# A change to a kernel

A Trainium2 kernel in Tile for eight cores. Each change is traced through the code before it is run; then its result is given, and at the end why.

## The inputs

From the reference program:

~~~python
D_MODEL = 1024
BATCH = 1
SEQ = 256
DEPTH = 1
N_HEADS = 8
HEAD_DIM = 128
ATTN_WIDTH = N_HEADS * HEAD_DIM
CONV_WIDTH = 1024
CONV_K = 3
MOBA_BLOCK = 256
MOBA_TOPK = 3
Q_CHUNK = 8
N_BUCKETS = 32
MAX_DISTANCE = 128
EPS = 1e-6
IN_WIDTHS = (ATTN_WIDTH, ATTN_WIDTH, ATTN_WIDTH, ATTN_WIDTH,
             CONV_WIDTH, CONV_WIDTH, CONV_WIDTH, CONV_WIDTH,
             D_MODEL, D_MODEL)
IN_COLS = sum(IN_WIDTHS)
IN_OFFSETS = tuple(int(o) for o in np.cumsum(IN_WIDTHS)[:-1])
kernel_name = "moba_shortconv_gated_hybrid_layer"
_drawn_inputs = setup_float32
def setup_float32(seed: int = 0) -> dict:
    key = jax.random.key(0)
    ks = jax.random.split(key, 13)
    nrm = jax.random.normal
    f32 = jnp.float32
    return {
        "x": nrm(ks[0], (BATCH, SEQ, D_MODEL), f32),
        "c": nrm(ks[1], (BATCH, D_MODEL), f32),
        "norm_g": 1.0 + 0.05 * nrm(ks[2], (DEPTH, D_MODEL), f32),
        "w_ada": 0.5 * D_MODEL ** -0.5 * nrm(ks[3], (DEPTH, D_MODEL, 3 * D_MODEL), f32),
        "b_ada": 0.1 * nrm(ks[4], (DEPTH, 3 * D_MODEL), f32),
        "w_in": D_MODEL ** -0.5 * nrm(ks[5], (DEPTH, D_MODEL, IN_COLS), f32),
        "conv_w": CONV_K ** -0.5 * nrm(ks[6], (DEPTH, CONV_K, CONV_WIDTH), f32),
        "w_o_attn": ATTN_WIDTH ** -0.5 * nrm(ks[7], (DEPTH, ATTN_WIDTH, D_MODEL), f32),
        "w_o_conv": CONV_WIDTH ** -0.5 * nrm(ks[8], (DEPTH, CONV_WIDTH, D_MODEL), f32),
        "w_out": D_MODEL ** -0.5 * nrm(ks[9], (DEPTH, D_MODEL, D_MODEL), f32),
        "rel_bias": 0.5 * nrm(ks[10], (N_BUCKETS, N_HEADS), f32),
        "final_g": 1.0 + 0.05 * nrm(ks[11], (D_MODEL,), f32),
    }
def setup_float32(seed=0):
    import zlib
    import numpy as np
    out = dict(_drawn_inputs(seed))
    spreads = {}
    factors = {'norm_g': 3.329, 'rel_bias': 4.818}
    for name, (base, spread) in spreads.items():
        noise = np.random.default_rng([zlib.crc32(name.encode()), seed]).standard_normal(out[name].shape)
        drawn = base * np.exp(spread * noise) if base else spread * noise
        out[name] = __import__('jax').numpy.asarray(drawn.astype(out[name].dtype))
    for name, factor in factors.items():
        out[name] = (out[name] * factor).astype(out[name].dtype)
    return out
def setup_inputs():
    return {k: jnp.asarray(v).astype(jnp.bfloat16) for k, v in setup_float32(0).items()}
~~~

## The kernel

This version passes the check below.

~~~python
import math
import ml_dtypes
import numpy as np
from concourse import bass, mybir
BF = mybir.dt.bfloat16
F32 = mybir.dt.float32
ALU = mybir.AluOpType
ACT = mybir.ActivationFunctionType
AX = mybir.AxisListType
MESH = ("core_a", "core_b", "hbm")
PAIR = ("core_a", "core_b")
MASK = -1.0e30
def input_shard_spec():
    return {
        "c": (None, MESH),
        "w_ada": (None, MESH, None),
        "conv_w": (None, None, PAIR),
        "w_o_attn": (None, PAIR, None),
        "w_o_conv": (None, PAIR, None),
        "w_out": (None, None, MESH),
        "rel_bias": (None, PAIR),
        "final_g": (MESH,),
    }
def _buckets(n):
    n = np.asarray(n)
    nf = np.maximum(n, 1).astype(np.float32)
    large = 16 + (np.log(nf / np.float32(16)) / np.float32(math.log(8.0)) * np.float32(16)).astype(np.int32)
    return np.where(n < 16, n, np.minimum(large, 31))
def _bucket_table():
    t = np.zeros((33, 384), np.float32)
    for j in range(384):
        if j <= 255:
            t[int(_buckets(255 - j)), j] = 1.0
        else:
            t[32, j] = MASK
    return t.astype(ml_dtypes.bfloat16)
def _role_table():
    t = np.zeros((2, 128, 4), np.float32)
    t[0, :, 0:3] = (1.0, 0.0, 128 ** -0.5)
    t[1, :, 0:3] = (0.0, 1.0, 1.0)
    t[1, 1:32, 3] = MASK
    t[1, 32, 3] = 1.0
    return t.reshape(256, 4)
def _after(tc, later, earlier, why):
    tc.add_manual_dep(
        later.ins,
        earlier.ins.name,
        mybir.DependencyInfo(mybir.DependencyClass.Sync, mybir.DependencyReason.DATA),
        reason=why,
    )
def kernel(tc, ins, outs):
    nc = tc.nc
    out = outs[0]
    V, S, G, T, SY = nc.vector, nc.scalar, nc.gpsimd, nc.tensor, nc.sync
    x, c, norm_g, w_ada, b_ada, w_in = (ins[k] for k in ("x", "c", "norm_g", "w_ada", "b_ada", "w_in"))
    conv_w, w_oa, w_oc, w_out = (ins[k] for k in ("conv_w", "w_o_attn", "w_o_conv", "w_out"))
    rel_bias, final_g = ins["rel_bias"], ins["final_g"]
    oh_d = nc.inline_tensor(_bucket_table(), name="oh_tab")
    role_d = nc.inline_tensor(_role_table(), name="role_tab")
    groups = [list(range(8))]
    with (
        tc.sbuf_pool(name="sb", bufs=1) as sb,
        tc.psum_pool(name="ps", bufs=1) as ps,
    ):
        def bank(shape, dt, name):
            return ps.tile(shape, dt, name=name, tag="bank", bufs=8)
        def tile(shape, dt, name):
            return sb.tile(shape, dt, name=name)
        modp = tile([128, 16], F32, "modp")
        mod_all = tile([128, 8, 16], F32, "mod_all")
        gatep = tile([128, 8], F32, "gatep")
        gate_all = tile([128, 8, 8], F32, "gate_all")
        g_own = [tile([128, 2, 128], BF, f"g_own{t}") for t in range(2)]
        yp = tile([128, 2, 8, 128], BF, "yp")
        y_all = [tile([128, 8, 128], BF, f"y_all{t}") for t in range(2)]
        m_own = [tile([128, 128], BF, f"m_own{t}") for t in range(2)]
        m_all = [tile([128, 8, 128], BF, f"m_all{t}") for t in range(2)]
        z_own = [tile([128, 65], F32, f"z_own{t}") for t in range(2)]
        z_all = [tile([128, 8, 65], F32, f"z_all{t}") for t in range(2)]
        shared = [t[:] for t in (mod_all, gate_all, *y_all, *m_all, *z_all)]
        with (
            tc.collective(replica_groups=groups, shared_outs=shared, sems=8) as cc,
            tc.manual_schedule(),
        ):
            def send(i, dst, src):
                cc.remote_dma_broadcast_einops(dst[:], src[:], remote_sem=cc.sems[i], repeat="R p f -> S p R f")
            def recv(i, dst):
                cc.wait_inc(cc.sems[i], 16, acquire=[dst[:]])
            S.preload_act_table_set("exp_and_others")
            warm = tile([128, 512], BF, "warm")
            V.memset(warm[:], 0.0)
            wada = tile([128, 3072], BF, "wada")
            xt = tile([128, 2, 1024], BF, "xt")
            x_v = x[0].rearrange("(t p) d -> p t d", p=128)
            SY.dma_start(out=wada[:, 0:1024], in_=w_ada[0][:, 0:1024])
            SY.dma_start(out=xt[:, 0, :], in_=x_v[:, 0, :])
            SY.dma_start(out=xt[:, 1, :], in_=x_v[:, 1, :])
            SY.dma_start(out=wada[:, 1024:2048], in_=w_ada[0][:, 1024:2048])
            ccol = tile([128, 1], BF, "ccol")
            S.dma_start(out=ccol[:], in_=c[0].unsqueeze(1))
            brow = tile([1, 3072], BF, "brow")
            S.dma_start(out=brow[:], in_=b_ada[:, :])
            ones = tile([128, 128], BF, "ones")
            V.memset(ones[:], 1.0)
            ident = tile([128, 128], BF, "ident")
            G.affine_select(
                out=ident[:], in_=ones[:], pattern=[[-1, 128]], compare_op=ALU.is_equal, fill=0.0,
                base=0, channel_multiplier=1,
            )
            rev = tile([128, 128], BF, "rev")
            G.affine_select(
                out=rev[:], in_=ones[:], pattern=[[1, 128]], compare_op=ALU.is_equal, fill=0.0,
                base=-127, channel_multiplier=1,
            )
            ngr = tile([8, 128], BF, "ngr")
            G.dma_start(out=ngr[:], in_=norm_g[0].rearrange("(k p) -> k p", p=128))
            oh = tile([33, 384], BF, "oh")
            G.dma_start(out=oh[:], in_=oh_d[:, :])
            rel = tile([33, 2], BF, "rel")
            V.memset(rel[:], 1.0)
            G.dma_start(out=rel[0:32, :], in_=rel_bias[:, :])
            pid = SY.partition_id()
            pida = S.partition_id()
            w_v = w_in[0].rearrange("(k p) n -> p k n", p=128)
            w4 = [None] * 4
            def load4(q, p, i):
                par = p & 1
                off = (par * 5120, par * 5120 + 1024, par * 2048 + 2048, par * 4096 + 3072)[i]
                w4[i] = tile([128, 8, 256], BF, f"w4_{i}")
                return q.dma_start(out=w4[i][:], in_=w_v[:, :, bass.ds(off + (p >> 1) * 256, 256)])
            role = tile([128, 4], F32, "role")
            S.dma_start(out=role[:], in_=role_d[bass.ds((pida & 1) * 128, 128), :])
            load4(S, pida, 0)
            eps = tile([128, 1], F32, "eps")
            V.memset(eps[:], 1e-6)
            mhalf = tile([128, 1], F32, "mhalf")
            V.memset(mhalf[:], -0.5)
            quart = tile([1, 1], BF, "quart")
            V.memset(quart[:], 0.25)
            u = [tile([128, 258], BF, f"u{h}") for h in range(2)]
            for h in range(2):
                G.memset(u[h][:, 0:2], 0.0)
            pidv = V.partition_id()
            pwarm = bank([128, 512], F32, "pwarm")
            def spin(src):
                T.matmul(pwarm[:, 0 : src.shape[-1]], lhsT=warm[:, 0:128], rhs=src, start=True, stop=True)
            for _ in range(8):
                spin(warm[:])
            th = tile([128, 1], F32, "th")
            S.activation(th[:], ccol[:], ACT.Tanh, scale=0.5)
            sc = tile([128, 1], BF, "sc")
            pm = bank([128, 16], F32, "pm")
            def cols(dst, lo, n):
                i0 = None
                for b in range(n):
                    o = lo + b * 128
                    i = T.matmul(dst[:, b : b + 1], lhsT=wada[:, o : o + 128], rhs=sc[:], start=False, stop=True, skip_group_check=True)
                    i0 = i0 or i
                return i0
            def bias(dst, lo, n):
                for b in range(n):
                    o = lo + b * 128
                    T.matmul(
                        dst[:, b : b + 1], lhsT=brow[:, o : o + 128], rhs=quart[:],
                        start=(b == 0), stop=False, skip_group_check=True,
                    )
            junk = tile([128, 512], BF, "junk")
            junk2 = tile([128, 512], BF, "junk2")
            ms = [[tile([128, 1], F32, f"ms{t}{i}") for i in range(2)] for t in range(2)]
            mt = [tile([128, 1], F32, f"mt{t}") for t in range(2)]
            rs = [tile([128, 1], F32, f"rs{t}") for t in range(2)]
            xh = [tile([128, 1024], BF, f"xh{t}") for t in range(2)]
            def stats(t):
                S.activation(junk[:], xt[:, t, 0:512], ACT.Square, scale=1.0 / 32.0, accum_out=ms[t][0][:])
                V.tensor_tensor_reduce(
                    out=junk2[:], in0=xt[:, t, 512:1024], in1=xt[:, t, 512:1024], scale=1.0 / 1024.0, scalar=1e-6,
                    op0=ALU.mult, op1=ALU.add, accum_out=ms[t][1][:],
                )
                V.tensor_tensor(out=mt[t][:], in0=ms[t][0][:], in1=ms[t][1][:], op=ALU.add)
                G.tensor_tensor(out=rs[t][:], in0=mt[t][:], in1=mhalf[:], op=ALU.pow)
            stats(0)
            V.scalar_tensor_tensor(out=sc[:], in0=th[:], scalar=1.0, in1=ccol[:], op0=ALU.add, op1=ALU.mult)
            bias(pm, 0, 16)
            cols(pm[:, 0:8], 0, 8)
            spin(warm[:, 0:384])
            cols(pm[:, 8:16], 1024, 8)
            png = bank([128, 8], BF, "png")
            T.transpose(png[:], ngr[:], ident[0:8, 0:8])
            spin(warm[:, 0:256])
            stats(1)
            relx = tile([33, 2], BF, "relx")
            S.activation(relx[:], rel[:], ACT.Identity, scale=role[0:33, 0:1], bias=role[0:33, 3:4])
            i_mod = V.tensor_scalar(out=modp[:], in0=pm[:], scalar1=0.5, scalar2=None, op0=ALU.mult)
            V.tensor_scalar(out=xh[0][:], in0=xt[:, 0, :], scalar1=rs[0][:], scalar2=None, op0=ALU.mult)
            ng = tile([128, 8], F32, "ng")
            V.tensor_copy(out=ng[:], in_=png[:])
            send(0, mod_all, modp)
            recv(0, mod_all)
            for i in range(2):
                hs = slice(i * 512, (i + 1) * 512)
                V.tensor_scalar(out=xh[1][:, hs], in0=xt[:, 1, hs], scalar1=rs[1][:], scalar2=None, op0=ALU.mult)
            px = [bank([128, 4, 256], BF, f"px{i}") for i in range(3)]
            where = {0: (0, 0), 2: (0, 1), 4: (0, 2), 6: (0, 3), 1: (1, 0), 3: (1, 1), 5: (1, 2), 7: (2, 0)}
            def flip(t, ks=(0, 2, 4, 6, 1, 3, 5, 7)):
                for k in ks:
                    b, i = where[k]
                    T.transpose(px[b][:, i, t * 128 : (t + 1) * 128], xh[t][:, k * 128 : (k + 1) * 128], ident[:])
            pe2 = bank([2, 384], F32, "pe2")
            T.matmul(pe2[:], lhsT=relx[:], rhs=oh[:], start=True, stop=True)
            erow = tile([2, 384], BF, "erow")
            S.copy(erow[:], pe2[:])
            flip(0)
            flip(1)
            _after(tc, load4(SY, pid, 1), i_mod, "keep the modulation exchange ahead of the weight stream")
            load4(SY, pid, 3)
            toep = tile([128, 2, 256], BF, "toep")
            for h in range(2):
                er = erow[h : h + 1, :]
                SY.dma_start(out=toep[:, h, :], in_=bass.AP(er.tensor, er.offset, [list(er.ap[0]), [1, 128], [1, 256]]))
            rows = tile([14, 128], BF, "rows")
            SY.dma_start(out=rows[0:6, :], in_=conv_w[0].rearrange("j (h p) -> (j h) p", p=128))
            SY.dma_start(out=rows[6:14, :], in_=b_ada[0][2048:3072].rearrange("(k p) -> k p", p=128))
            load4(SY, pid, 2)
            SY.dma_start(out=wada[:, 2048:3072], in_=w_ada[0][:, 2048:3072])
            wm = [tile([128, 8, 128], BF, f"wm{i}") for i in range(2)]
            def load_m(i):
                SY.dma_start(out=wm[i][:], in_=w_v[:, :, bass.ds(pid * 128 + 8192 + i * 1024, 128)])
            load_m(0)
            wo = tile([128, 2, 1024], BF, "wo")
            with tc.If((pid & 1) == 0) as cmp:
                SY.dma_start(out=wo[:], in_=w_oa[0].rearrange("(h p) n -> p h n", p=128))
            with cmp.Else():
                SY.dma_start(out=wo[:], in_=w_oc[0].rearrange("(h p) n -> p h n", p=128))
            load_m(1)
            wout = tile([128, 8, 128], BF, "wout")
            SY.dma_start(out=wout[:], in_=w_out[0].rearrange("(k p) n -> p k n", p=128))
            fg = tile([128, 128], BF, "fg")
            SY.dma_start(out=fg[:], in_=final_g[:].unsqueeze(0).to_broadcast([128, 128]))
            spin(warm[:])
            mods = tile([128, 16], F32, "mods")
            V.tensor_reduce(out=mods[:], in_=mod_all[:].rearrange("p r b -> p b r"), axis=AX.X, op=ALU.add)
            gs = tile([128, 8], F32, "gs")
            V.scalar_tensor_tensor(out=gs[:], in0=mods[:, 8:16], scalar=1.0, in1=ng[:], op0=ALU.add, op1=ALU.mult)
            hT = [tile([128, 256], BF, f"hT{k}") for k in range(8)]
            for k in range(8):
                b, i = where[k]
                src = px[b][:, i, :]
                if b != 1:
                    V.tensor_scalar(
                        out=hT[k][:], in0=src, scalar1=gs[:, k : k + 1], scalar2=mods[:, k : k + 1],
                        op0=ALU.mult, op1=ALU.add,
                    )
                else:
                    S.activation(hT[k][:], src, ACT.Identity, scale=gs[:, k : k + 1], bias=mods[:, k : k + 1])
            def proj(i, h, p=None, ks=range(8)):
                p = p or bank([128, 256], F32, f"pj{i}{h}")
                for k in ks:
                    T.matmul(
                        p[:], lhsT=w4[i][:, k, h * 128 : (h + 1) * 128], rhs=hT[k][:], start=(k == 0), stop=(k == 7)
                    )
                return p
            qT = [tile([128, 256], BF, f"qT{h}") for h in range(2)]
            kT = [tile([128, 256], BF, f"kT{h}") for h in range(2)]
            y0 = tile([128, 256], BF, "y0")
            pq = [bank([128, 256], F32, f"pq{h}") for h in range(2)]
            for k in range(8):
                for h in range(2):
                    proj(0, h, pq[h], (k,))
            for h in range(2):
                S.activation(qT[h][:], pq[h][:], ACT.Copy, scale=role[:, 2:3])
            p = proj(1, 0)
            prr = bank([128, 14], BF, "prr")
            T.transpose(prr[:], rows[:], ident[0:14, 0:14])
            V.tensor_copy(out=kT[0][:], in_=p[:])
            V.tensor_tensor(out=u[0][:, 2:258], in0=qT[0][:], in1=kT[0][:], op=ALU.mult)
            rt = tile([128, 14], F32, "rt")
            V.tensor_copy(out=rt[:], in_=prr[:])
            taps = tile([128, 6], F32, "taps")
            V.tensor_scalar(out=taps[:], in0=rt[:, 0:6], scalar1=role[:, 1:2], scalar2=None, op0=ALU.mult)
            dg = tile([128, 3, 128], BF, "dg")
            for j in range(3):
                G.tensor_scalar(
                    out=dg[:, j, :], in0=ident[:], scalar1=taps[:, 2 * j + 1 : 2 * j + 2], scalar2=None, op0=ALU.mult
                )
            S.activation(y0[:], u[0][:, 2:258], ACT.Identity, scale=taps[:, 4:5], bias=role[:, 0:1])
            p = proj(1, 1)
            V.tensor_copy(out=kT[1][:], in_=p[:])
            V.tensor_tensor(out=u[1][:, 2:258], in0=qT[1][:], in1=kT[1][:], op=ALU.mult)
            def tap(j):
                V.scalar_tensor_tensor(
                    out=y0[:], in0=u[0][:, j : j + 256], scalar=taps[:, 2 * j : 2 * j + 1], in1=y0[:],
                    op0=ALU.mult, op1=ALU.add,
                )
            tap(1)
            pg = [bank([128, 256], F32, f"pg{h}") for h in range(2)]
            proj(3, 0, pg[0], range(0, 4))
            nmax = [tile([128, 1], F32, f"nmax{j}") for j in range(4)]
            ssum = [tile([128, 2], F32, f"ssum{h}") for h in range(2)]
            dp = tile([128, 4, 128], BF, "dp")
            pp = [tile([128, 384], BF, f"pp{h}") for h in range(2)]
            seg = ((0, 128), (128, 384))
            for h in range(2):
                for t in range(2):
                    a, b = seg[t]
                    w = b - a
                    j = 2 * h + t
                    pl = bank([128, 256], F32, f"pl{j}")
                    T.matmul(pl[:, 0:w], lhsT=qT[h][:, t * 128 : (t + 1) * 128], rhs=kT[h][:, 0:w], start=True, stop=False)
                    T.matmul(pl[:, 0:w], lhsT=rev[:], rhs=toep[:, h, 256 - w : 256], start=False, stop=True)
                    V.tensor_reduce(out=nmax[j][:], in_=pl[:, 0:w], axis=AX.X, op=ALU.max, negate=True)
                    S.activation(
                        pp[h][:, a:b], pl[:, 0:w], ACT.Exp, bias=nmax[j][:], accum_out=ssum[h][:, t : t + 1]
                    )
            proj(3, 0, pg[0], range(4, 8))
            proj(3, 1, pg[1])
            tap(0)
            def norm(h):
                V.reciprocal(ssum[h][:], ssum[h][:])
                for t in range(2):
                    V.tensor_scalar(
                        out=dp[:, 2 * h + t, :], in0=ident[:], scalar1=ssum[h][:, t : t + 1], scalar2=None, op0=ALU.mult
                    )
            tg = [tile([128, 256], BF, f"tg{h}") for h in range(2)]
            sg = tile([128, 2, 256], BF, "sg")
            norm(0)
            for h in range(2):
                S.activation(tg[h][:], pg[h][:], ACT.Tanh, scale=0.5)
            norm(1)
            for h in range(2):
                V.scalar_tensor_tensor(out=sg[:, h, :], in0=tg[h][:], scalar=1.0, in1=pg[h][:], op0=ALU.add, op1=ALU.mult)
            V.tensor_tensor(out=sg[:, 0, :], in0=sg[:, 0, :], in1=y0[:], op=ALU.mult)
            vv = [tile([128, 256], BF, f"vv{t}") for t in range(2)]
            def values(t):
                pv = bank([128, 256], F32, f"pv{t}")
                for k in range(8):
                    T.matmul(
                        pv[:], lhsT=hT[k][:, t * 128 : (t + 1) * 128], rhs=w4[2][:, k, :], start=(k == 0), stop=(k == 7)
                    )
                S.copy(vv[t][:], pv[:])
            pT = [tile([128, 2, 128 * (t + 1)], BF, f"pT{t}") for t in range(2)]
            def weights(t):
                pt = bank([128, 2, 128 * (t + 1)], F32, f"pt{t}")
                for h in range(2):
                    for i in range(t + 1):
                        T.matmul(
                            pt[:, h, i * 128 : (i + 1) * 128], lhsT=pp[h][:, (t + i) * 128 : (t + i + 1) * 128],
                            rhs=dp[:, 2 * h + t, :], start=True, stop=True,
                        )
                S.copy(pT[t][:], pt[:])
            def mix(t):
                p = bank([128, 2, 128], F32, f"pa{t}")
                for h in range(2):
                    for i in range(t + 1):
                        T.matmul(
                            p[:, h, :], lhsT=vv[i][:, h * 128 : (h + 1) * 128], rhs=pT[t][:, h, i * 128 : (i + 1) * 128],
                            start=(i == 0), stop=(i == t),
                        )
                V.tensor_tensor(out=g_own[t][:], in0=p[:], in1=sg[:, :, t * 128 : (t + 1) * 128], op=ALU.mult)
            def project(t):
                for b in range(0, 8, 2):
                    p = bank([128, 2, 128], F32, f"yb{b}{t}")
                    for i in range(2):
                        for h in range(2):
                            T.matmul(
                                p[:, i, :], lhsT=wo[:, h, (b + i) * 128 : (b + i + 1) * 128], rhs=g_own[t][:, h, :],
                                start=(h == 0), stop=(h == 1),
                            )
                    if b % 4 == 0:
                        V.tensor_copy(out=yp[:, t, b : b + 2, :], in_=p[:])
                    else:
                        S.copy(yp[:, t, b : b + 2, :], p[:])
                cc.remote_dma_broadcast_einops(
                    y_all[t][:], yp[:, t], remote_sem=cc.sems[2 + t], rearrange="R p S f -> S p R f"
                )
            pmm = [None, None]
            tm = [tile([128, 2, 128], BF, f"tm{t}") for t in range(2)]
            def mproj(t, i, ks=range(8)):
                if pmm[t] is None:
                    pmm[t] = bank([128, 2, 128], F32, f"pmm{t}")
                for k in ks:
                    T.matmul(
                        pmm[t][:, i, :], lhsT=wm[i][:, k, :], rhs=hT[k][:, t * 128 : (t + 1) * 128],
                        start=(k == 0), stop=(k == 7),
                    )
            values(0)
            weights(0)
            weights(1)
            pc = bank([128, 256], F32, "pc")
            for j in range(3):
                T.matmul(pc[:], lhsT=dg[:, j, :], rhs=u[1][:, j : j + 256], start=(j == 0), stop=(j == 2))
            V.scalar_tensor_tensor(
                out=sg[:, 1, :], in0=pc[:], scalar=role[:, 0:1], in1=sg[:, 1, :], op0=ALU.add, op1=ALU.mult
            )
            mix(0)
            values(1)
            pgt = bank([128, 8], F32, "pgt")
            for b in range(8):
                o = 2048 + b * 128
                T.matmul(pgt[:, b : b + 1], lhsT=wada[:, o : o + 128], rhs=sc[:], start=True, stop=True)
            gb8 = tile([128, 8], F32, "gb8")
            V.tensor_scalar(out=gb8[:], in0=rt[:, 6:14], scalar1=0.25 * 0.125, scalar2=None, op0=ALU.mult)
            V.scalar_tensor_tensor(out=gatep[:], in0=pgt[:], scalar=0.125, in1=gb8[:], op0=ALU.mult, op1=ALU.add)
            send(1, gate_all, gatep)
            recv(1, gate_all)
            project(0)
            mix(1)
            mproj(0, 0)
            project(1)
            recv(2, y_all[0])
            recv(3, y_all[1])
            mproj(0, 1)
            S.activation(tm[0][:], pmm[0][:], ACT.Tanh, scale=0.5)
            xo = tile([128, 2, 128], BF, "xo")
            V.tensor_copy(out=xo[:], in_=xt[:, :, bass.ds(pidv * 128, 128)])
            def merge(t):
                py = bank([128, 2, 128], F32, f"py{t}")
                for o in range(2):
                    for j in range(4):
                        T.matmul(py[:, o, :], lhsT=ident[:], rhs=y_all[t][:, 2 * j + o, :], start=(j == 0), stop=(j == 3))
                mm = tile([128, 2, 128], BF, f"mm{t}")
                V.scalar_tensor_tensor(out=mm[:], in0=tm[t][:], scalar=1.0, in1=py[:], op0=ALU.add, op1=ALU.mult)
                V.tensor_tensor(out=m_own[t][:], in0=mm[:, 0, :], in1=mm[:, 1, :], op=ALU.add)
                send(4 + t, m_all[t], m_own[t])
            merge(0)
            mproj(1, 0)
            mproj(1, 1)
            i_tm = S.activation(tm[1][:], pmm[1][:], ACT.Tanh, scale=0.5)
            _after(tc, S.preload_act_table(ACT.Sqrt), i_tm, "table for the final norm")
            gcf = tile([128, 1], F32, "gcf")
            V.tensor_reduce(
                out=gcf[:], in_=gate_all[:].rearrange("p r b -> p b r")[:, bass.ds(pidv, 1), :], axis=AX.X, op=ALU.add
            )
            gcol = tile([128, 1], BF, "gcol")
            V.tensor_copy(out=gcol[:], in_=gcf[:])
            pgb = bank([128, 128], F32, "pgb")
            T.matmul(pgb[:], lhsT=gcol[:].to_broadcast([128, 128]), rhs=ident[:], start=True, stop=True)
            wog = tile([128, 8, 128], BF, "wog")
            gb = tile([128, 128], BF, "gb")
            V.tensor_copy(out=gb[:], in_=pgb[:])
            merge(1)
            for t in range(2):
                recv(4 + t, m_all[t])
            V.tensor_tensor(out=wog[:], in0=wout[:], in1=gb[:].unsqueeze(1).to_broadcast([128, 8, 128]), op=ALU.mult)
            for t in range(2):
                p = bank([128, 128], F32, f"pz{t}")
                T.matmul(p[:], lhsT=ident[:], rhs=xo[:, t, :], start=True, stop=False)
                for k in range(8):
                    T.matmul(p[:], lhsT=m_all[t][:, k, :], rhs=wog[:, k, :], start=False, stop=(k == 7))
                V.tensor_tensor(out=z_own[t][:].bitcast(BF)[:, 0:128], in0=p[:], in1=fg[:], op=ALU.mult)
                S.activation(junk[:, 0:128], p[:], ACT.Square, scale=1.0 / 32.0, accum_out=z_own[t][:, 64:65])
                send(6 + t, z_all[t], z_own[t])
            for t in range(2):
                recv(6 + t, z_all[t])
            out_v = out[0].rearrange("(t p) (r f) -> p t r f", p=128, f=128)
            fs = [tile([128, 1], F32, f"fs{t}") for t in range(2)]
            ob = [tile([128, 8, 128], BF, f"ob{t}") for t in range(2)]
            def scale_out(t):
                V.tensor_scalar(
                    out=ob[t][:], in0=z_all[t][:].bitcast(BF)[:, :, 0:128], scalar1=fs[t][:], scalar2=None, op0=ALU.mult
                )
                SY.dma_start(out=out_v[:, t], in_=ob[t][:])
            for t in range(2):
                V.tensor_reduce(out=fs[t][:], in_=z_all[t][:, :, 64], axis=AX.X, op=ALU.add)
                S.activation(fs[t][:], fs[t][:], ACT.Sqrt, bias=eps[:])
                if t == 0:
                    V.reciprocal(fs[0][:], fs[0][:])
            scale_out(0)
            V.reciprocal(fs[1][:], fs[1][:])
            scale_out(1)
~~~

## The check

Each version is built for the chip and then run in the instruction-level simulator with its race detector on. The run must end, and the outputs must be finite and agree with the reference within bounds. A version can fail by a data race, a semaphore race, a deadlock, NaN or inf, wrong values, a read of memory that it has not written, or a refusal by the build. The simulator fills memory that was never written with NaN and refuses most reads of bytes that still belong to an earlier tile. Tile gives a tile its slot at its first write; tiles of one tag take their slots in the order in which the code first writes them, while other ready work may be reordered; a deadlock over slots is found when the kernel is built.

## Change 1, to the kernel above

~~~diff
--- before.py
+++ after.py
@@ -12,6 +12,7 @@
 MASK = -1.0e30
 def input_shard_spec():
     return {
+        "x": (None, MESH, None),
         "c": (None, MESH),
         "w_ada": (None, MESH, None),
         "conv_w": (None, None, PAIR),
@@ -77,150 +78,189 @@
         m_all = [tile([128, 8, 128], BF, f"m_all{t}") for t in range(2)]
         z_own = [tile([128, 65], F32, f"z_own{t}") for t in range(2)]
         z_all = [tile([128, 8, 65], F32, f"z_all{t}") for t in range(2)]
-        shared = [t[:] for t in (mod_all, gate_all, *y_all, *m_all, *z_all)]
+        xs = [tile([128, 128], BF, f"xs{i}") for i in range(2)]
+        xa = [tile([128, 8, 128], BF, f"xa{i}") for i in range(2)]
+        x32 = tile([32, 8, 128], BF, "x32")
+        xo = tile([32, 8, 128], BF, "xo")
+        shared = [t[:] for t in (mod_all, gate_all, *xa, xo, *y_all, *m_all, *z_all)]
         with (
-            tc.collective(replica_groups=groups, shared_outs=shared, sems=8) as cc,
+            tc.collective(replica_groups=groups, shared_outs=shared, sems=10) as cc,
             tc.manual_schedule(),
         ):
             def send(i, dst, src):
                 cc.remote_dma_broadcast_einops(dst[:], src[:], remote_sem=cc.sems[i], repeat="R p f -> S p R f")
             def recv(i, dst):
                 cc.wait_inc(cc.sems[i], 16, acquire=[dst[:]])
+            ccol = tile([128, 1], BF, "ccol")
+            S.dma_start(out=ccol[:], in_=c[0].unsqueeze(1))
             S.preload_act_table_set("exp_and_others")
             warm = tile([128, 512], BF, "warm")
             V.memset(warm[:], 0.0)
             wada = tile([128, 3072], BF, "wada")
-            xt = tile([128, 2, 1024], BF, "xt")
-            x_v = x[0].rearrange("(t p) d -> p t d", p=128)
-            SY.dma_start(out=wada[:, 0:1024], in_=w_ada[0][:, 0:1024])
-            SY.dma_start(out=xt[:, 0, :], in_=x_v[:, 0, :])
-            SY.dma_start(out=xt[:, 1, :], in_=x_v[:, 1, :])
-            SY.dma_start(out=wada[:, 1024:2048], in_=w_ada[0][:, 1024:2048])
-            ccol = tile([128, 1], BF, "ccol")
-            S.dma_start(out=ccol[:], in_=c[0].unsqueeze(1))
-            brow = tile([1, 3072], BF, "brow")
-            S.dma_start(out=brow[:], in_=b_ada[:, :])
-            ones = tile([128, 128], BF, "ones")
+            x16 = tile([128, 256], BF, "x16")
+            SY.dma_start(out=x16[:], in_=x[0].rearrange("r (q f) -> (r q) f", q=4))
+            for i in range(2):
+                SY.dma_start(out=wada[:, i * 1024 : (i + 1) * 1024], in_=w_ada[0][:, i * 1024 : (i + 1) * 1024])
+            bl = tile([128, 128], F32, "bl")
+            V.memset(bl[:], 1.0)
+            ones = tile([128, 224], BF, "ones")
             V.memset(ones[:], 1.0)
+            ngr = tile([24, 128], BF, "ngr")
+            G.dma_start(out=ngr[0:8, :], in_=norm_g[0].rearrange("(k p) -> k p", p=128))
+            G.dma_start(out=ngr[8:24, :], in_=b_ada[0][0:2048].rearrange("(k p) -> k p", p=128))
+            blk = tile([128, 128], F32, "blk")
+            G.affine_select(
+                out=bl[:], in_=bl[:], pattern=[[-4, 32], [0, 4]], compare_op=ALU.is_ge, fill=0.0,
+                base=0, channel_multiplier=1,
+            )
+            G.affine_select(
+                out=blk[:], in_=bl[:], pattern=[[4, 32], [0, 4]], compare_op=ALU.is_ge, fill=0.0,
+                base=3, channel_multiplier=-1,
+            )
             ident = tile([128, 128], BF, "ident")
             G.affine_select(
-                out=ident[:], in_=ones[:], pattern=[[-1, 128]], compare_op=ALU.is_equal, fill=0.0,
+                out=ident[:], in_=ones[:, 0:128], pattern=[[-1, 128]], compare_op=ALU.is_equal, fill=0.0,
                 base=0, channel_multiplier=1,
             )
-            rev = tile([128, 128], BF, "rev")
-            G.affine_select(
-                out=rev[:], in_=ones[:], pattern=[[1, 128]], compare_op=ALU.is_equal, fill=0.0,
-                base=-127, channel_multiplier=1,
-            )
-            ngr = tile([8, 128], BF, "ngr")
-            G.dma_start(out=ngr[:], in_=norm_g[0].rearrange("(k p) -> k p", p=128))
-            oh = tile([33, 384], BF, "oh")
-            G.dma_start(out=oh[:], in_=oh_d[:, :])
             rel = tile([33, 2], BF, "rel")
             V.memset(rel[:], 1.0)
-            G.dma_start(out=rel[0:32, :], in_=rel_bias[:, :])
+            mhalf = tile([128, 1], F32, "mhalf")
+            V.memset(mhalf[:], -0.5)
+            eps = tile([128, 1], F32, "eps")
+            V.memset(eps[:], 1e-6)
             pid = SY.partition_id()
             pida = S.partition_id()
             w_v = w_in[0].rearrange("(k p) n -> p k n", p=128)
-            w4 = [None] * 4
-            def load4(q, p, i):
-                par = p & 1
+            w4 = [tile([128, 8, 256], BF, f"w4_{i}") for i in range(4)]
+            def load4(i, ks=slice(0, 8)):
+                par = pid & 1
                 off = (par * 5120, par * 5120 + 1024, par * 2048 + 2048, par * 4096 + 3072)[i]
-                w4[i] = tile([128, 8, 256], BF, f"w4_{i}")
-                return q.dma_start(out=w4[i][:], in_=w_v[:, :, bass.ds(off + (p >> 1) * 256, 256)])
+                return SY.dma_start(out=w4[i][:, ks, :], in_=w_v[:, ks, bass.ds(off + (pid >> 1) * 256, 256)])
+            load4(0)
             role = tile([128, 4], F32, "role")
             S.dma_start(out=role[:], in_=role_d[bass.ds((pida & 1) * 128, 128), :])
-            load4(S, pida, 0)
-            eps = tile([128, 1], F32, "eps")
-            V.memset(eps[:], 1e-6)
-            mhalf = tile([128, 1], F32, "mhalf")
-            V.memset(mhalf[:], -0.5)
-            quart = tile([1, 1], BF, "quart")
-            V.memset(quart[:], 0.25)
-            u = [tile([128, 258], BF, f"u{h}") for h in range(2)]
-            for h in range(2):
-                G.memset(u[h][:, 0:2], 0.0)
-            pidv = V.partition_id()
+            junk = tile([128, 512], BF, "junk")
+            ms = tile([128, 1], F32, "ms")
+            V.tensor_tensor_reduce(
+                out=junk[:, 0:256], in0=x16[:], in1=x16[:], scale=1.0 / 1024.0, scalar=0.25e-6,
+                op0=ALU.mult, op1=ALU.add, accum_out=ms[:],
+            )
             pwarm = bank([128, 512], F32, "pwarm")
-            def spin(src):
-                T.matmul(pwarm[:, 0 : src.shape[-1]], lhsT=warm[:, 0:128], rhs=src, start=True, stop=True)
-            for _ in range(8):
-                spin(warm[:])
+            def spin(n):
+                T.matmul(pwarm[:, 0:n], lhsT=warm[:, 0:128], rhs=warm[:, 0:n], start=True, stop=True)
+            for _ in range(4):
+                spin(512)
+            pss = bank([128, 1], F32, "pss")
+            T.matmul(pss[:], lhsT=blk[:], rhs=ms[:], start=True, stop=True)
+            rs = tile([128, 1], F32, "rs")
+            G.tensor_tensor(out=rs[:], in0=pss[:], in1=mhalf[:], op=ALU.pow)
             th = tile([128, 1], F32, "th")
             S.activation(th[:], ccol[:], ACT.Tanh, scale=0.5)
             sc = tile([128, 1], BF, "sc")
+            V.scalar_tensor_tensor(out=sc[:], in0=th[:], scalar=1.0, in1=ccol[:], op0=ALU.add, op1=ALU.mult)
             pm = bank([128, 16], F32, "pm")
-            def cols(dst, lo, n):
-                i0 = None
-                for b in range(n):
-                    o = lo + b * 128
-                    i = T.matmul(dst[:, b : b + 1], lhsT=wada[:, o : o + 128], rhs=sc[:], start=False, stop=True, skip_group_check=True)
-                    i0 = i0 or i
-                return i0
-            def bias(dst, lo, n):
-                for b in range(n):
-                    o = lo + b * 128
-                    T.matmul(
-                        dst[:, b : b + 1], lhsT=brow[:, o : o + 128], rhs=quart[:],
-                        start=(b == 0), stop=False, skip_group_check=True,
-                    )
-            junk = tile([128, 512], BF, "junk")
-            junk2 = tile([128, 512], BF, "junk2")
-            ms = [[tile([128, 1], F32, f"ms{t}{i}") for i in range(2)] for t in range(2)]
-            mt = [tile([128, 1], F32, f"mt{t}") for t in range(2)]
-            rs = [tile([128, 1], F32, f"rs{t}") for t in range(2)]
-            xh = [tile([128, 1024], BF, f"xh{t}") for t in range(2)]
-            def stats(t):
-                S.activation(junk[:], xt[:, t, 0:512], ACT.Square, scale=1.0 / 32.0, accum_out=ms[t][0][:])
-                V.tensor_tensor_reduce(
-                    out=junk2[:], in0=xt[:, t, 512:1024], in1=xt[:, t, 512:1024], scale=1.0 / 1024.0, scalar=1e-6,
-                    op0=ALU.mult, op1=ALU.add, accum_out=ms[t][1][:],
+            def cols(lo, n):
+                for b in range(lo, lo + n):
+                    T.matmul(pm[:, b : b + 1], lhsT=wada[:, b * 128 : (b + 1) * 128], rhs=sc[:], start=True, stop=True)
+            spin(512)
+            png = bank([128, 24], BF, "png")
+            T.transpose(png[:], ngr[:], ident[0:24, 0:24])
+            ng = tile([128, 24], F32, "ng")
+            V.tensor_copy(out=ng[:], in_=png[:])
+            b8 = tile([128, 16], F32, "b8")
+            V.tensor_scalar(out=b8[:], in0=ng[:, 8:24], scalar1=0.125, scalar2=None, op0=ALU.mult)
+            cols(0, 8)
+            xh = tile([128, 256], BF, "xh")
+            V.tensor_scalar(out=xh[:], in0=x16[:], scalar1=rs[:], scalar2=None, op0=ALU.mult)
+            px = [bank([128, 2, 128], BF, f"px{i}") for i in range(2)]
+            for i in range(2):
+                for j in range(2):
+                    T.transpose(px[i][:, j, :], xh[:, j * 128 : (j + 1) * 128], ident[:])
+            cols(8, 8)
+            i_x = []
+            for i, copy in ((0, V.tensor_copy), (1, S.copy)):
+                i_x.append(
+                    copy(
+                        xs[i][:].rearrange("p (q c r) -> p q c r", q=2, c=2),
+                        px[i][:].rearrange("p c (r q) -> p q c r", q=4)[:, 2 * i : 2 * i + 2],
+                    )
                 )
-                V.tensor_tensor(out=mt[t][:], in0=ms[t][0][:], in1=ms[t][1][:], op=ALU.add)
-                G.tensor_tensor(out=rs[t][:], in0=mt[t][:], in1=mhalf[:], op=ALU.pow)
-            stats(0)
-            V.scalar_tensor_tensor(out=sc[:], in0=th[:], scalar=1.0, in1=ccol[:], op0=ALU.add, op1=ALU.mult)
-            bias(pm, 0, 16)
-            cols(pm[:, 0:8], 0, 8)
-            spin(warm[:, 0:384])
-            cols(pm[:, 8:16], 1024, 8)
-            png = bank([128, 8], BF, "png")
-            T.transpose(png[:], ngr[:], ident[0:8, 0:8])
-            spin(warm[:, 0:256])
-            stats(1)
+            i_mod = V.scalar_tensor_tensor(out=modp[:], in0=pm[:], scalar=0.5, in1=b8[:], op0=ALU.mult, op1=ALU.add)
+            send(0, mod_all, modp)
+            for i in range(2):
+                send(8 + i, xa[i], xs[i])
+            recv(0, mod_all)
+            for i in range(2):
+                recv(8 + i, xa[i])
+            rev = tile([128, 128], BF, "rev")
+            G.affine_select(
+                out=rev[:], in_=ones[:, 0:128], pattern=[[1, 128]], compare_op=ALU.is_equal, fill=0.0,
+                base=-127, channel_multiplier=1,
+            )
+            oh = tile([33, 384], BF, "oh")
+            G.dma_start(out=oh[:], in_=oh_d[:, :])
+            G.dma_start(out=rel[0:32, :], in_=rel_bias[:, :])
+            sel = tile([32, 224], BF, "sel")
+            G.affine_select(
+                out=sel[:], in_=ones[0:32, :], pattern=[[-1, 224]], compare_op=ALU.is_equal, fill=0.0,
+                base=96, channel_multiplier=1,
+            )
+            u = [tile([128, 258], BF, f"u{h}") for h in range(2)]
+            for h in range(2):
+                G.memset(u[h][:, 0:2], 0.0)
+            pidv = V.partition_id()
+            for _ in range(4):
+                spin(512)
             relx = tile([33, 2], BF, "relx")
             S.activation(relx[:], rel[:], ACT.Identity, scale=role[0:33, 0:1], bias=role[0:33, 3:4])
-            i_mod = V.tensor_scalar(out=modp[:], in0=pm[:], scalar1=0.5, scalar2=None, op0=ALU.mult)
-            V.tensor_scalar(out=xh[0][:], in0=xt[:, 0, :], scalar1=rs[0][:], scalar2=None, op0=ALU.mult)
-            ng = tile([128, 8], F32, "ng")
-            V.tensor_copy(out=ng[:], in_=png[:])
-            send(0, mod_all, modp)
-            recv(0, mod_all)
-            for i in range(2):
-                hs = slice(i * 512, (i + 1) * 512)
-                V.tensor_scalar(out=xh[1][:, hs], in0=xt[:, 1, hs], scalar1=rs[1][:], scalar2=None, op0=ALU.mult)
-            px = [bank([128, 4, 256], BF, f"px{i}") for i in range(3)]
-            where = {0: (0, 0), 2: (0, 1), 4: (0, 2), 6: (0, 3), 1: (1, 0), 3: (1, 1), 5: (1, 2), 7: (2, 0)}
-            def flip(t, ks=(0, 2, 4, 6, 1, 3, 5, 7)):
+            _after(tc, load4(1, slice(0, 4)), i_x[1], "keep the first exchanges ahead of the weight stream")
+            load4(1, slice(4, 8))
+            load4(3)
+            erow = tile([2, 384], BF, "erow")
+            toep = tile([128, 2, 256], BF, "toep")
+            mods = tile([128, 16], F32, "mods")
+            V.tensor_reduce(out=mods[:], in_=mod_all[:].rearrange("p r b -> p b r"), axis=AX.X, op=ALU.add)
+            gs = tile([128, 8], F32, "gs")
+            V.scalar_tensor_tensor(out=gs[:], in0=mods[:, 8:16], scalar=1.0, in1=ng[:, 0:8], op0=ALU.add, op1=ALU.mult)
+            hT = [tile([128, 256], BF, f"hT{k}") for k in range(8)]
+            def modulate(k):
+                src = xa[k // 4][:, :, (k % 4) * 32 : (k % 4 + 1) * 32]
+                dst = hT[k][:].rearrange("p (R r) -> p R r", r=32)
+                if k % 4 != 1:
+                    V.tensor_scalar(
+                        out=dst, in0=src, scalar1=gs[:, k : k + 1], scalar2=mods[:, k : k + 1], op0=ALU.mult, op1=ALU.add
+                    )
+                else:
+                    S.activation(dst, src, ACT.Identity, scale=gs[:, k : k + 1], bias=mods[:, k : k + 1])
+            for k in range(8):
+                modulate(k)
+            def proj(i, h, p=None, ks=range(8)):
+                p = p or bank([128, 256], F32, f"pj{i}{h}")
                 for k in ks:
-                    b, i = where[k]
-                    T.transpose(px[b][:, i, t * 128 : (t + 1) * 128], xh[t][:, k * 128 : (k + 1) * 128], ident[:])
+                    T.matmul(
+                        p[:], lhsT=w4[i][:, k, h * 128 : (h + 1) * 128], rhs=hT[k][:], start=(k == 0), stop=(k == 7)
+                    )
+                return p
+            qT = [tile([128, 256], BF, f"qT{h}") for h in range(2)]
+            kT = [tile([128, 256], BF, f"kT{h}") for h in range(2)]
+            y0 = tile([128, 256], BF, "y0")
+            pq = [bank([128, 256], F32, f"pq{h}") for h in range(2)]
+            for k in range(8):
+                for h in range(2):
+                    proj(0, h, pq[h], (k,))
+            for h in range(2):
+                S.activation(qT[h][:], pq[h][:], ACT.Copy, scale=role[:, 2:3])
             pe2 = bank([2, 384], F32, "pe2")
             T.matmul(pe2[:], lhsT=relx[:], rhs=oh[:], start=True, stop=True)
-            erow = tile([2, 384], BF, "erow")
             S.copy(erow[:], pe2[:])
-            flip(0)
-            flip(1)
-            _after(tc, load4(SY, pid, 1), i_mod, "keep the modulation exchange ahead of the weight stream")
-            load4(SY, pid, 3)
-            toep = tile([128, 2, 256], BF, "toep")
             for h in range(2):
                 er = erow[h : h + 1, :]
                 SY.dma_start(out=toep[:, h, :], in_=bass.AP(er.tensor, er.offset, [list(er.ap[0]), [1, 128], [1, 256]]))
             rows = tile([14, 128], BF, "rows")
             SY.dma_start(out=rows[0:6, :], in_=conv_w[0].rearrange("j (h p) -> (j h) p", p=128))
             SY.dma_start(out=rows[6:14, :], in_=b_ada[0][2048:3072].rearrange("(k p) -> k p", p=128))
-            load4(SY, pid, 2)
+            load4(2)
+            SY.dma_start(out=x32[:], in_=x[0].rearrange("r (S f) -> r S f", f=128))
             SY.dma_start(out=wada[:, 2048:3072], in_=w_ada[0][:, 2048:3072])
             wm = [tile([128, 8, 128], BF, f"wm{i}") for i in range(2)]
             def load_m(i):
@@ -236,38 +276,6 @@
             SY.dma_start(out=wout[:], in_=w_out[0].rearrange("(k p) n -> p k n", p=128))
             fg = tile([128, 128], BF, "fg")
             SY.dma_start(out=fg[:], in_=final_g[:].unsqueeze(0).to_broadcast([128, 128]))
-            spin(warm[:])
-            mods = tile([128, 16], F32, "mods")
-            V.tensor_reduce(out=mods[:], in_=mod_all[:].rearrange("p r b -> p b r"), axis=AX.X, op=ALU.add)
-            gs = tile([128, 8], F32, "gs")
-            V.scalar_tensor_tensor(out=gs[:], in0=mods[:, 8:16], scalar=1.0, in1=ng[:], op0=ALU.add, op1=ALU.mult)
-            hT = [tile([128, 256], BF, f"hT{k}") for k in range(8)]
-            for k in range(8):
-                b, i = where[k]
-                src = px[b][:, i, :]
-                if b != 1:
-                    V.tensor_scalar(
-                        out=hT[k][:], in0=src, scalar1=gs[:, k : k + 1], scalar2=mods[:, k : k + 1],
-                        op0=ALU.mult, op1=ALU.add,
-                    )
-                else:
-                    S.activation(hT[k][:], src, ACT.Identity, scale=gs[:, k : k + 1], bias=mods[:, k : k + 1])
-            def proj(i, h, p=None, ks=range(8)):
-                p = p or bank([128, 256], F32, f"pj{i}{h}")
-                for k in ks:
-                    T.matmul(
-                        p[:], lhsT=w4[i][:, k, h * 128 : (h + 1) * 128], rhs=hT[k][:], start=(k == 0), stop=(k == 7)
-                    )
-                return p
-            qT = [tile([128, 256], BF, f"qT{h}") for h in range(2)]
-            kT = [tile([128, 256], BF, f"kT{h}") for h in range(2)]
-            y0 = tile([128, 256], BF, "y0")
-            pq = [bank([128, 256], F32, f"pq{h}") for h in range(2)]
-            for k in range(8):
-                for h in range(2):
-                    proj(0, h, pq[h], (k,))
-            for h in range(2):
-                S.activation(qT[h][:], pq[h][:], ACT.Copy, scale=role[:, 2:3])
             p = proj(1, 0)
             prr = bank([128, 14], BF, "prr")
             T.transpose(prr[:], rows[:], ident[0:14, 0:14])
@@ -400,25 +408,38 @@
             gb8 = tile([128, 8], F32, "gb8")
             V.tensor_scalar(out=gb8[:], in0=rt[:, 6:14], scalar1=0.25 * 0.125, scalar2=None, op0=ALU.mult)
             V.scalar_tensor_tensor(out=gatep[:], in0=pgt[:], scalar=0.125, in1=gb8[:], op0=ALU.mult, op1=ALU.add)
+            cc.remote_dma_broadcast_einops(xo[:], x32[:], remote_sem=cc.sems[1], rearrange="R p S f -> S p R f")
             send(1, gate_all, gatep)
-            recv(1, gate_all)
+            cc.wait_inc(cc.sems[1], 32, acquire=[gate_all[:], xo[:]])
             project(0)
             mix(1)
             mproj(0, 0)
+            gcf = tile([128, 1], F32, "gcf")
+            V.tensor_reduce(
+                out=gcf[:], in_=gate_all[:].rearrange("p r b -> p b r")[:, bass.ds(pidv, 1), :], axis=AX.X, op=ALU.add
+            )
+            gcol = tile([128, 1], BF, "gcol")
+            V.tensor_copy(out=gcol[:], in_=gcf[:])
             project(1)
+            pgb = bank([128, 128], F32, "pgb")
+            T.matmul(pgb[:], lhsT=gcol[:].to_broadcast([128, 128]), rhs=ident[:], start=True, stop=True)
+            wog = tile([128, 8, 128], BF, "wog")
+            gb = tile([128, 128], BF, "gb")
+            V.tensor_copy(out=gb[:], in_=pgb[:])
+            V.tensor_tensor(out=wog[:], in0=wout[:], in1=gb[:].unsqueeze(1).to_broadcast([128, 8, 128]), op=ALU.mult)
             recv(2, y_all[0])
             recv(3, y_all[1])
             mproj(0, 1)
             S.activation(tm[0][:], pmm[0][:], ACT.Tanh, scale=0.5)
-            xo = tile([128, 2, 128], BF, "xo")
-            V.tensor_copy(out=xo[:], in_=xt[:, :, bass.ds(pidv * 128, 128)])
             def merge(t):
-                py = bank([128, 2, 128], F32, f"py{t}")
+                mm = tile([128, 2, 128], BF, f"mm{t}")
                 for o in range(2):
+                    py = bank([128, 128], F32, f"py{t}{o}")
                     for j in range(4):
-                        T.matmul(py[:, o, :], lhsT=ident[:], rhs=y_all[t][:, 2 * j + o, :], start=(j == 0), stop=(j == 3))
-                mm = tile([128, 2, 128], BF, f"mm{t}")
-                V.scalar_tensor_tensor(out=mm[:], in0=tm[t][:], scalar=1.0, in1=py[:], op0=ALU.add, op1=ALU.mult)
+                        T.matmul(py[:], lhsT=ident[:], rhs=y_all[t][:, 2 * j + o, :], start=(j == 0), stop=(j == 3))
+                    V.scalar_tensor_tensor(
+                        out=mm[:, o, :], in0=tm[t][:, o, :], scalar=1.0, in1=py[:], op0=ALU.add, op1=ALU.mult
+                    )
                 V.tensor_tensor(out=m_own[t][:], in0=mm[:, 0, :], in1=mm[:, 1, :], op=ALU.add)
                 send(4 + t, m_all[t], m_own[t])
             merge(0)
@@ -426,24 +447,15 @@
             mproj(1, 1)
             i_tm = S.activation(tm[1][:], pmm[1][:], ACT.Tanh, scale=0.5)
             _after(tc, S.preload_act_table(ACT.Sqrt), i_tm, "table for the final norm")
-            gcf = tile([128, 1], F32, "gcf")
-            V.tensor_reduce(
-                out=gcf[:], in_=gate_all[:].rearrange("p r b -> p b r")[:, bass.ds(pidv, 1), :], axis=AX.X, op=ALU.add
-            )
-            gcol = tile([128, 1], BF, "gcol")
-            V.tensor_copy(out=gcol[:], in_=gcf[:])
-            pgb = bank([128, 128], F32, "pgb")
-            T.matmul(pgb[:], lhsT=gcol[:].to_broadcast([128, 128]), rhs=ident[:], start=True, stop=True)
-            wog = tile([128, 8, 128], BF, "wog")
-            gb = tile([128, 128], BF, "gb")
-            V.tensor_copy(out=gb[:], in_=pgb[:])
             merge(1)
             for t in range(2):
                 recv(4 + t, m_all[t])
-            V.tensor_tensor(out=wog[:], in0=wout[:], in1=gb[:].unsqueeze(1).to_broadcast([128, 8, 128]), op=ALU.mult)
             for t in range(2):
                 p = bank([128, 128], F32, f"pz{t}")
-                T.matmul(p[:], lhsT=ident[:], rhs=xo[:, t, :], start=True, stop=False)
+                for i in range(4):
+                    T.matmul(
+                        p[:], lhsT=sel[:, 96 - 32 * i : 224 - 32 * i], rhs=xo[:, 4 * t + i, :], start=(i == 0), stop=False
+                    )
                 for k in range(8):
                     T.matmul(p[:], lhsT=m_all[t][:, k, :], rhs=wog[:, k, :], start=False, stop=(k == 7))
                 V.tensor_tensor(out=z_own[t][:].bitcast(BF)[:, 0:128], in0=p[:], in1=fg[:], op=ALU.mult)
~~~

### Trace

1. The diff, hunk by hunk.
- Shard spec: `x` becomes sharded over `MESH` on the token axis, so each core holds [32, 1024].
- Shared tiles: adds `xs`, `xa`, `x32`, `xo`; `xa` and `xo` join `shared`; `sems` goes from 8 to 10.
- Prologue: `xt`, `brow` and `quart` go. `x16` [128, 256] holds a quarter row per partition. `bl` and `blk` form a block mask. `ngr` grows to [24, 128]. `w4` tiles are declared early, and `load4` runs on `SY` with a `ks` slice.
- Statistics: `ms`, new PSUM tile `pss`, `rs` from `G.tensor_tensor`. `cols` uses `start=True, stop=True`. `png` is [128, 24], and `b8` is new.
- Exchange: `xh`, two `px` banks, `xs[i]` sent on `sems[8+i]` into `xa[i]`; `sel` [32, 224]; `modulate` reads `xa`; `pq` and `pe2` move.
- Load of `x32`; the old `hT` block is removed.
- `xo` is exchanged on `sems[1]` with a wait of 32; `gcf`, `pgb` and `wog` move earlier; `merge` takes one bank per `o`.
- The residual enters `pz{t}` through four `sel` matmuls.

2. Layout of `x16`. The view `"r (q f) -> (r q) f", q=4` puts row r, quarter q on partition 4r+q: partition 0 is row 0 features 0–255, partition 61 is row 15 features 256–511, partition 127 is row 31 features 768–1023. Each partition's `ms` is its sum of squares over 1024 plus `0.25e-6`. Four of them add to the mean square plus 1e-6, which equals the old constant.

3. Does `blk` group the right partitions? Read as base + multiplier × partition + pattern, as `ident` implies, the first select keeps p − 4a ≥ 0 for column (a, b), and the second keeps 3 − p + 4a ≥ 0. Column group 0 keeps p = 0..3, group 15 keeps 60..63, group 31 keeps 124..127. `bl` is first written by `V.memset(bl[:], 1.0)`. The matmul `T.matmul(pss[:], lhsT=blk[:], rhs=ms[:], start=True, stop=True)` has both operands in fp32 and gives each partition its row's total. The mask is right.

4. Is each operand of the `rs` instruction legal for its engine? The three lines are:
`pss = bank([128, 1], F32, "pss")`
`T.matmul(pss[:], lhsT=blk[:], rhs=ms[:], start=True, stop=True)`
`G.tensor_tensor(out=rs[:], in0=pss[:], in1=mhalf[:], op=ALU.pow)`
`bank` returns `ps.tile(...)` from `tc.psum_pool`, so `pss` lies in PSUM. `G` is `nc.gpsimd` by `V, S, G, T, SY = nc.vector, nc.scalar, nc.gpsimd, nc.tensor, nc.sync`. In the old code the input was `mt[t]`, made by `tile(...)` in SBUF and written by `V.tensor_tensor`. No added line copies `pss` to SBUF, and the engine is named explicitly. The Trainium skill, "PSUM — Partial Sum Buffer", states that GpSimd has neither a read nor a write port to PSUM, and that any GpSimd instruction with a PSUM operand fails the compiler back end's verifier. The instruction is outside any conditional and is traced on every core. This is an operand that the hardware rules forbid, found at build.

5. The other GpSimd instructions. The selects use `bl`, `blk`, `ones`, `ident`, `rev` and `sel`, the memsets use `u`, the `dg` products use `ident` and `taps`, and the `G.dma_start` loads write `ngr`, `oh` and `rel`. All come from `tile`, so line 3 of step 4 is the only offender on that engine.

6. `cols` and the bias. Each of the 16 matmuls writes one column of `pm` with `start=True`. The same skill page says such a matmul clears bits over the bank but leaves data in place; nothing accumulates here, so columns 0–15 all survive. The scale: `sc` is twice silu(c), and `scalar=0.5` restores it. `b8` is `ng[:, 8:24]` times 0.125, and eight cores sum to one bias. The old path gave 0.25 × 0.5 = 0.125 per core, the same number. `ngr[8:24]` holds `b_ada[0:2048]` as 16 rows, matching b = 0..15.

7. The `xs` layout. `px[i][f, j, 4r+q]` is feature 256q + 128j + f of row r, so k = 2q + c. Both banks receive the same two transposes. `xs[0]` takes q = 0, 1 and `xs[1]` takes q = 2, 3, at column (2q' + c) × 32 + r. In `modulate`, k = 0 reads `xa[0]` columns 0–31 (q 0, c 0); k = 5 reads `xa[1]` columns 32–63 (q 2, c 1, so 2×2+1 = 5); k = 7 reads columns 96–127 (q 3, c 1). The token is 32R + r. VectorE reads `px[0]` and ScalarE reads `px[1]`, two live tiles in different banks. No fault appears here.

8. Semaphores. `sems[8]` and `sems[9]` each get one `send` and one wait for 16, inside `sems=10`. `sems[1]` now carries two broadcasts, and `cc.wait_inc(cc.sems[1], 32, acquire=[gate_all[:], xo[:]])` waits for the full total. The Trainium skill, "DMA: Bandwidth & Descriptors", warns that a partial count on a shared semaphore can be met by the wrong transfer; no wait here asks for 16 on `sems[1]`, so both must have landed. The moved read of `gate_all` and the reads of `xo` follow that wait. `x32` is written by its `SY.dma_start` before the send.

9. The residual. `sel[p, c]` is 1 where c = 96 + p. The slice for i starts at 96 − 32i, so output partition m = p + 32i. For i = 0 the slice is 96:224 and rows 0–31 land; for i = 3 it is 0:128 and rows 96–127 land. `xo[:, 4t+i, :]` comes from core 4t+i, tokens 128t + 32i + p. Only i = 0 has `start=True`, it writes all 128 partitions, and the rest add. The values match the old `ident` matmul.

10. Bank slots. In write order before the exchange: `pwarm`, `pss`, `png`, `pm`, `px0`, `px1`, six of eight. All but `pwarm` are read before the sends, and `pwarm` ends with the last `spin`, ahead of `pq`. Each `py{t}{o}` is consumed at once by its `scalar_tensor_tensor`. `pgb` is read by the next copy, and `pmm[0]` stays live beside it until `tm[0]`. The count stays under eight. SBUF use does not grow, since `xt`, `brow` and the two old `xh` tiles go.

11. Other first reads. `rel` is set by `V.memset`, then rows 0–31 by the DMA that precedes `relx` in the code. `load4(1, ...)` covers ks 0–3 and 4–7. `toep` is filled after `S.copy(erow[:], pe2[:])` and before the logits. `wout` is loaded before the moved `wog` product. Each has its writer.

12. Weighing. Layouts, scales, semaphore counts and slots all close. The one fault is in step 4: a GpSimd `tensor_tensor` whose first input is the PSUM tile `pss`. It is independent of schedule and data, and it is met at build, before any simulation. The forecast is a refusal by the build.

Verdict before the run: the build refuses it (chance of passing: 2 in 100).

### Result

The version was refused by the build.

~~~text
ValueError: I-178 (InstTensorTensor): ins[0], tensor 'pss_175', is in PSUM, which the Pool engine (nc.gpsimd) cannot read or write, and the compiler refuses it. Issue this instruction on nc.vector or nc.scalar, or give it a tensor in SBUF
~~~

## Why change 1 failed

Another version passed the same check. Against the failing version:

~~~diff
--- before.py
+++ after.py
@@ -153,7 +153,9 @@
             pss = bank([128, 1], F32, "pss")
             T.matmul(pss[:], lhsT=blk[:], rhs=ms[:], start=True, stop=True)
             rs = tile([128, 1], F32, "rs")
-            G.tensor_tensor(out=rs[:], in0=pss[:], in1=mhalf[:], op=ALU.pow)
+            var = tile([128, 1], F32, "var")
+            V.tensor_copy(out=var[:], in_=pss[:])
+            G.tensor_tensor(out=rs[:], in0=var[:], in1=mhalf[:], op=ALU.pow)
             th = tile([128, 1], F32, "th")
             S.activation(th[:], ccol[:], ACT.Tanh, scale=0.5)
             sc = tile([128, 1], BF, "sc")
~~~

The message names I-178, an `InstTensorTensor` whose `ins[0]` is `pss_175`. That is `G.tensor_tensor(out=rs[:], in0=pss[:], in1=mhalf[:], op=ALU.pow)`. `G` is `nc.gpsimd`, the Pool engine of the message. `pss = bank([128, 1], F32, "pss")` comes from `ps.tile(...)` of `tc.psum_pool`, and the matmul on `blk` and `ms` writes the row totals there. No line moves them to SBUF before GpSimd reads them, so the build stops at this operand, before any simulation.

The deciding rule is that GpSimd can neither read nor write PSUM. The message states it, and the Trainium skill, "PSUM — Partial Sum Buffer", agrees: the engine has no PSUM port, and the compiler back end's verifier rejects such an operand.

The kernel before the change has the same `ALU.pow` on GpSimd, but its input `mt[t]` is an SBUF tile written by `V.tensor_tensor`. The change replaced that producer with a matmul, whose output can only lie in PSUM.

The repair adds `var = tile([128, 1], F32, "var")` and `V.tensor_copy(out=var[:], in_=pss[:])`, and passes `in0=var[:]`. VectorE may read PSUM, the copy is fp32 to fp32, and all three operands of the GpSimd instruction are then in SBUF. This cures the fault; it does not merely silence the check.

On a chip. The build refuses this version, so no program exists and nothing reaches a chip.

The trace in hindsight. Step 4 decided it: it traced `pss` to `tc.psum_pool` and `G` to `nc.gpsimd`, and applied the PSUM rule. 

Step 3 rested on a reading of `affine_select` inferred from `ident`, and step 9 used the same reading. Step 10 counted six banks before the exchange and asserted "The count stays under eight" for the later part without a full count. The failing version was not run, so it tested none of these. The repaired version keeps those lines and passes, which supports, in the build and the simulator only, the mask, the `xs` layout, the wait for 32 on `cc.sems[1]`, the slots and step 5's claim of a single offender. The trace named no second fault.

To carry over. When a change makes a matmul the producer of a value that was computed in SBUF, list the engine of each reader of the new PSUM tile: a reader on `nc.gpsimd` needs a VectorE or ScalarE copy into SBUF first.
